# A change to a kernel

A Trainium2 kernel in Tile. Each change is traced through the code before it is run; then its result is given, and at the end why.

## The inputs

From the reference program:

~~~python
D_MODEL = 1024
BATCH = 1
SEQ = 512
DEPTH = 2
N_MIXERS = 2
HEAD_DIM = 64
V_DIM = 2 * HEAD_DIM
N_HEADS = D_MODEL // V_DIM
QK_WIDTH = N_HEADS * 2 * HEAD_DIM
V_WIDTH = N_HEADS * V_DIM
ROT_DIM = HEAD_DIM // 4
ROPE_THETA = 500000.0
Q_BLOCK = 128
CONV_WIDTH = 3
CONV_DIM = D_MODEL
D_FF = 4 * D_MODEL
EPS = 1e-6
N_ATTN = (DEPTH + 1) // 2
N_CONV = DEPTH // 2
kernel_name = "hybrid_diffattn_shortconv_sandwich"
_drawn_inputs = setup_inputs
def setup_inputs(seed: int = 0) -> dict:
    key = jax.random.key(seed)
    ks = jax.random.split(key, 20)
    f32 = jnp.float32
    D = D_MODEL
    def nrm(k, shape, scale):
        return jax.random.normal(k, shape, f32) * scale
    return {
        "x": nrm(ks[0], (BATCH, SEQ, D), 1.0),
        "attn_w_qkv": nrm(ks[1], (N_ATTN, D, 2 * QK_WIDTH + V_WIDTH), D ** -0.5),
        "attn_w_o": nrm(ks[2], (N_ATTN, V_WIDTH, D), V_WIDTH ** -0.5),
        "attn_lambda_q1": nrm(ks[3], (N_ATTN, HEAD_DIM), 0.1),
        "attn_lambda_k1": nrm(ks[4], (N_ATTN, HEAD_DIM), 0.1),
        "attn_lambda_q2": nrm(ks[5], (N_ATTN, HEAD_DIM), 0.1),
        "attn_lambda_k2": nrm(ks[6], (N_ATTN, HEAD_DIM), 0.1),
        "attn_subln_g": 1.0 + nrm(ks[7], (N_ATTN, V_DIM), 0.02),
        "conv_w_in": nrm(ks[8], (N_CONV, D, 3 * CONV_DIM), D ** -0.5),
        "conv_w": nrm(ks[9], (N_CONV, CONV_WIDTH, CONV_DIM), CONV_WIDTH ** -0.5),
        "conv_w_out": nrm(ks[10], (N_CONV, CONV_DIM, D), CONV_DIM ** -0.5),
        "mlp_w_up": nrm(ks[11], (DEPTH, D, D_FF), D ** -0.5),
        "mlp_w_down": nrm(ks[12], (DEPTH, D_FF, D), D_FF ** -0.5),
        "norm_mixer_pre": 1.0 + nrm(ks[13], (DEPTH, D), 0.02),
        "norm_mixer_post": 1.0 + nrm(ks[14], (DEPTH, D), 0.02),
        "norm_mlp_pre": 1.0 + nrm(ks[15], (DEPTH, D), 0.02),
        "norm_mlp_post": 1.0 + nrm(ks[16], (DEPTH, D), 0.02),
    }
def setup_inputs(seed=0):
    import zlib
    import numpy as np
    out = dict(_drawn_inputs(seed))
    spreads = {}
    factors = {'attn_lambda_q2': 64.0,
     'attn_subln_g': 7.956,
     'norm_mlp_pre': 2.735,
     'norm_mlp_post': 3.34,
     'norm_mixer_post': 2.91}
    for name, (base, spread) in spreads.items():
        noise = np.random.default_rng([zlib.crc32(name.encode()), seed]).standard_normal(out[name].shape)
        drawn = base * np.exp(spread * noise) if base else spread * noise
        out[name] = __import__('jax').numpy.asarray(drawn.astype(out[name].dtype))
    for name, factor in factors.items():
        out[name] = (out[name] * factor).astype(out[name].dtype)
    return out
~~~

## The kernel

This version passes the check below.

~~~python
from contextlib import ExitStack
import numpy as np
import concourse.bass as bass
import concourse.tile as tile
from concourse import mybir
from concourse.masks import make_causal_mask, make_identity
from concourse._compat import with_exitstack
F32 = mybir.dt.float32
F32R = mybir.dt.float32r
AF = mybir.ActivationFunctionType
ALU = mybir.AluOpType
AX = mybir.AxisListType
P = 128
T = 512
NB = T // P
D = 1024
KT = D // P
FF = 4 * D
FT = FF // P
H = 8
HD = 64
EPS = 1e-6
LAMBDA_INIT = 0.8 - 0.6 * 1.0
DOWN_GROUPS = (4, 4, 4, 4, 4, 4, 2, 6)
MASKED = -3.0e38
SLOTS = 9
RAWS = 3
@with_exitstack
def trunk(ctx: ExitStack, tc: tile.TileContext, x, xT, w_qk, w_v, w_o, w_in, w_out,
          w_up, w_down, rows, cols, lam4, rope, out):
    nc = tc.nc
    PE, ACT, DVE, POOL = nc.tensor, nc.scalar, nc.vector, nc.gpsimd
    const = ctx.enter_context(tc.tile_pool(name="const", bufs=1))
    wp = ctx.enter_context(tc.tile_pool(name="wp", bufs=SLOTS))
    up_ = ctx.enter_context(tc.tile_pool(name="u", bufs=9))
    st = ctx.enter_context(tc.tile_pool(name="st", bufs=4))
    ps = ctx.enter_context(tc.tile_pool(name="ps", bufs=1, space=bass.MemoryType.PSUM))
    banks = {i: ps.tile([P, 512], F32, name=f"bank{i}") for i in (0, 1, 6, 7)}
    joined = ExitStack()
    ps2 = joined.enter_context(tc.tile_pool(name="ps2", bufs=1, space=bass.MemoryType.PSUM))
    pairs = [ps2.tile([P, 2, 512], F32, name=f"pair{i}") for i in range(2)]
    banks.update({2 + i: pairs[i // 2][:, i % 2, :] for i in range(4)})
    ALL = slice(None)
    def small(name, n=1):
        return st.tile([P, n], F32, tag=f"st{n}", name=name, bufs=12)
    def part(pair, *idx):
        return pair[0][idx], pair[1][idx]
    def mm3(o, a, b, start, stop):
        PE.matmul(o, lhsT=a[0], rhs=b[0], start=start, stop=False)
        PE.matmul(o, lhsT=a[0], rhs=b[1], start=False, stop=False)
        PE.matmul(o, lhsT=a[1], rhs=b[0], start=False, stop=stop)
    def rsqrt(r, ms, eps):
        DVE.tensor_scalar(r, ms, eps, None, op0=ALU.add)
        POOL.tensor_tensor(r, r, mhalf[:, :ms.shape[-1]], op=ALU.pow)
        return r
    due = []
    def after(n, fn):
        due.append([n, fn])
    def step(fn):
        fn()
        for d in due:
            d[0] -= 1
        while due and min(d[0] for d in due) <= 0:
            k = min(range(len(due)), key=lambda i: due[i][0])
            due.pop(k)[1]()
    starts = [sum(DOWN_GROUPS[:g]) for g in range(len(DOWN_GROUPS))]
    group = [list(range(s, s + n)) for s, n in zip(starts, DOWN_GROUPS)]
    conv_order = [8, 16, 0, 9, 17, 1] + [r * KT + ct for ct in range(2, KT) for r in (1, 2, 0)]
    order = [("v", k, w_v[k]) for k in range(KT)]
    order += [(n, h, w_qk[2 * h + i]) for h in range(H) for i, n in enumerate("qk")]
    order += [("wo", k, w_o[k]) for k in range(KT)]
    def mlp_order(l):
        o = [(f"up{l}", i, w_up[l, i]) for i in group[0]]
        for g in range(len(group)):
            if g + 1 < len(group):
                o += [(f"up{l}", i, w_up[l, i]) for i in group[g + 1]]
            o += [(f"dn{l}", i, w_down[l, i]) for i in group[g]]
        return o
    order += mlp_order(0)
    order += [("ci", i, w_in[i]) for i in conv_order]
    order += [("wc", k, w_out[k]) for k in range(KT)]
    order += mlp_order(1)
    place = {(n, i): j for j, (n, i, _) in enumerate(order)}
    raws, units, xts = [], [], []
    n_done = [0]
    def issue():
        while len(raws) < min(len(order), len(units) + RAWS):
            n, i, src = order[len(raws)]
            if n == "v":
                xt = t512(ap, f"xt_{i}", "a", RAWS)
                nc.sync.dma_start(xt, xT[i])
                xts.append(xt)
            raw = wp.tile([P, 1024], F32, tag="raw", name=f"raw_{n}_{i}", bufs=RAWS)
            for s in pieces(len(raws) == 0):
                nc.sync.dma_start(raw[:, s], src[:, s])
            raws.append(raw)
    def pieces(cut):
        return (slice(0, 512), slice(512, 1024)) if cut else (slice(0, 1024),)
    def split_to(j):
        for j_ in range(len(units), min(j + 1, len(order), n_done[0] + SLOTS)):
            n, i, _ = order[j_]
            raw = raws[j_]
            if n == "v":
                split_xT(i)
            hi = wp.tile([P, 1024], F32R, tag="whi", name=f"hi_{n}_{i}")
            lo = wp.tile([P, 1024], F32R, tag="wlo", name=f"lo_{n}_{i}")
            for s in pieces(j_ < 2 or n in "qk"):
                (DVE.tensor_copy if j_ < 1 else ACT.copy)(hi[:, s], raw[:, s])
                DVE.tensor_tensor(lo[:, s], raw[:, s], hi[:, s].bitcast(F32), op=ALU.subtract)
            units.append((hi, lo))
            issue()
    def use(n, i, lead=3):
        j = place[n, i]
        split_to(j + lead)
        assert j < len(units), (n, i)
        return units[j]
    def done(n, i):
        assert place[n, i] == n_done[0], (n, i)
        n_done[0] += 1
    def u_tile(name):
        return (up_.tile([P, T], F32R, tag="u_hi", name=f"{name}_hi"),
                up_.tile([P, T], F32R, tag="u_lo", name=f"{name}_lo"))
    hT = (const.tile([P, KT, T], F32R, name="hT_hi"), const.tile([P, KT, T], F32R, name="hT_lo"))
    acc = const.tile([P, NB, D], F32, name="acc")
    col = const.tile([P, 33], F32, name="col")
    nc.sync.dma_start(col, cols)
    g_pre = col[:, 0:8]
    w_conv = col[:, 9:33].rearrange("p (k c) -> p k c", k=3)
    def split_xT(kt):
        hi, lo, g = hT[0][:, kt, :], hT[1][:, kt, :], g_pre[:, kt:kt + 1]
        ACT.activation(hi, xts[kt], AF.Copy, scale=g)
        DVE.scalar_tensor_tensor(lo, xts[kt], g, hi.bitcast(F32), op0=ALU.mult, op1=ALU.subtract)
    attn = ExitStack()
    ap = attn.enter_context(tc.tile_pool(name="attn", bufs=2))
    ropes = ap.tile([P, 2, 2, T], F32, name="ropes", bufs=1)
    def t512(pool, name, tag, bufs):
        return pool.tile([P, 512], F32, tag=tag, name=name, bufs=bufs)
    issue()
    ident = const.tile([P, P], F32, name="ident")
    make_identity(nc, ident)
    mask = const.tile([P, P], F32, name="mask")
    make_causal_mask(nc, mask, MASKED)
    mhalf = const.tile([P, 4], F32, name="mhalf")
    POOL.memset(mhalf, -0.5)
    ones = const.tile([P, P], F32, name="ones")
    POOL.memset(ones, 1.0)
    g_sub = const.tile([P, 1], F32, name="g_sub")
    DVE.tensor_scalar(g_sub, col[:, 8:9], (1.0 - LAMBDA_INIT) * P ** 0.5, None, op0=ALU.mult)
    ss0 = small("ss0", 4)
    for kt in range(KT):
        w = use("v", kt, lead=1)
        last = kt == KT - 1
        def one(b, n, ai, bi):
            PE.matmul(banks[2 * b + n], lhsT=hT[ai][:, kt, b * P:(b + 1) * P], rhs=w[bi][:, n * 512:(n + 1) * 512],
                      start=kt == 0 and ai + bi == 0, stop=last and ai == 1)
        passes = [(0, 0), (0, 1), (1, 0)]
        if last:
            for b in range(NB):
                for n in range(2):
                    for a in passes:
                        one(b, n, *a)
        else:
            for a in passes:
                for n in range(2):
                    for b in range(NB):
                        one(b, n, *a)
        done("v", kt)
        if kt in (2, 3, 4, 5):
            b = kt - 2
            xb = ap.tile([P, D], F32, tag="p", name=f"xb_{b}")
            nc.sync.dma_start(xb, x[b * P:(b + 1) * P, :])
            after(1, lambda b=b, xb=xb: ACT.activation(xb, xb, AF.Square, scale=D ** -0.5, accum_out=ss0[:, b:b + 1]))
        step(lambda: None)
    for i in range(2):
        nc.sync.dma_start(ropes[:, i], rope)
    r0 = rsqrt(small("r0", 4), ss0, EPS)
    dg = t512(ap, "dg", "c", 2)
    for b in range(NB):
        POOL.tensor_scalar(dg[:, b * P:(b + 1) * P], ident, r0[:, b:b + 1], None, op0=ALU.mult)
    v_sb = acc
    for b in range(NB):
        for n in range(2):
            o = v_sb[:, b, n * 512:(n + 1) * 512]
            if n == 0:
                ACT.activation(o, banks[2 * b + n], AF.Copy, scale=r0[:, b:b + 1])
            else:
                DVE.tensor_scalar(o, banks[2 * b + n], r0[:, b:b + 1], None, op0=ALU.mult)
    def rope_tables():
        r_ps = banks[7]
        for b in range(NB):
            PE.matmul(r_ps[:, b * P:(b + 1) * P], lhsT=ones, rhs=dg[:, b * P:(b + 1) * P], start=True, stop=True)
        for i, sc in enumerate((HD ** -0.5, 1.0)):
            for j in range(2):
                DVE.scalar_tensor_tensor(ropes[:, i, j], r_ps, sc, ropes[:, i, j], op0=ALU.mult, op1=ALU.mult)
    l4 = ap.tile([P, 4, HD], F32, tag="a", name="l4", bufs=3)
    nc.sync.dma_start(l4, lam4.partition_broadcast(P))
    lp = ap.tile([P, 2, HD], F32, tag="aT", name="lp", bufs=2)
    DVE.tensor_tensor(lp, l4[:, 0:4:2, :], l4[:, 1:4:2, :], op=ALU.mult)
    ls = small("ls", 2)
    DVE.tensor_reduce(ls, lp, axis=AX.X, op=ALU.add)
    le = small("le", 2)
    ACT.activation(le, ls, AF.Exp)
    neg_lam = const.tile([P, 1], F32, name="neg_lam")
    DVE.tensor_tensor(neg_lam, le[:, 1:2], le[:, 0:1], op=ALU.subtract)
    DVE.tensor_scalar(neg_lam, neg_lam, -LAMBDA_INIT, None, op0=ALU.add)
    swap = [(j + 8) % 16 if j < 16 else j for j in range(32)]
    qk, oT = {}, {}
    def rotate(i, which, h, p):
        sw = t512(ap, f"sw_{which}{h}", "c", 2)
        DVE.stream_shuffle(sw, p, swap)
        t1 = t512(ap, f"t1_{which}{h}", "d", 2)
        DVE.tensor_tensor(t1, p, ropes[:, i, 0], op=ALU.mult)
        POOL.tensor_tensor(sw, sw, ropes[:, i, 1], op=ALU.mult)
        POOL.tensor_tensor(t1, t1, sw, op=ALU.add)
        hi = ap.tile([P, T], F32R, tag=f"{which}hi", name=f"{which}hi_{h}")
        lo = ap.tile([P, T], F32R, tag=f"{which}lo", name=f"{which}lo_{h}")
        qk[which, h] = hi, lo
        def split():
            ACT.copy(hi, t1)
            DVE.tensor_tensor(lo, t1, hi.bitcast(F32), op=ALU.subtract)
        after(6, split)
    def projections():
        for h in range(H):
            for i, which in enumerate("qk"):
                w = use(which, h, lead=1)
                p = banks[i]
                for kt in range(KT):
                    yield lambda: mm3(p, part(w, ALL, slice(kt * P, (kt + 1) * P)), part(hT, ALL, kt),
                                      kt == 0, kt == KT - 1)
                done(which, h)
                rotate(i, which, h, p)
    def out_projection(name, tiles, ends, runs):
        last = {b: max(r for r, run in enumerate(runs) if run[0] == b) for b in range(NB)}
        left = {k: NB for k in range(KT)}
        for r, (b, bk, ks) in enumerate(runs):
            o = banks[bk], banks[bk + 1]
            for k in ks:
                while k not in tiles or (due and name == "wo" and k == KT - 1):
                    yield lambda: None
                w = use(name, k, lead=2)
                for n in range(2):
                    yield lambda: mm3(o[n], part(tiles[k], ALL, slice(b * P, (b + 1) * P)),
                                      part(w, ALL, slice(n * 512, (n + 1) * 512)), k == 0, k == KT - 1)
                left[k] -= 1
                if left[k] == 0:
                    done(name, k)
            if last[b] == r:
                ends(b, o)
    def wo_end(b, o):
        block_end(f"wo{b}", b, o, norm_rows[0], norm_rows[1], 12)
    def fillers():
        yield from projections()
        yield from out_projection("wo", oT, wo_end, [
            (0, 0, range(6)), (1, 4, range(6)), (0, 0, (6,)), (1, 4, (6,)), (2, 2, range(4)), (0, 0, (7,)),
            (2, 2, (4, 5)), (1, 4, (7,)), (2, 2, (6, 7)), (3, 0, range(KT))])
    unit = {}
    def at(u, stage):
        if 0 <= u < H * NB:
            stage(u)
    def stage_scores(u):
        h, i = divmod(u, NB)
        q, k = qk["q", h], qk["k", h]
        w = (i + 1) * P
        s = pairs[u % 2] if u < 31 else pairs[0]
        for a, b_ in ((0, 0), (0, 1), (1, 0)):
            for c in range(2):
                cr = slice(c * HD, (c + 1) * HD)
                PE.matmul(s[:, c, :max(w, 256)], lhsT=q[a][cr, i * P:(i + 1) * P], rhs=k[b_][cr, :max(w, 256)],
                          start=a + b_ == 0, stop=a == 1)
        nm = small(f"nm_{u}", 2)
        sums = small(f"sums_{u}", 2)
        p = ap.tile([P, 2, T], F32, tag="p", name=f"p_{u}")
        dgl = s[:, :, i * P:w]
        DVE.tensor_tensor(dgl, dgl, mask.unsqueeze(1).broadcast_to([P, 2, P]), op=ALU.add)
        DVE.tensor_reduce(nm, s[:, :, :w], axis=AX.X, op=ALU.max, negate=True)
        unit[u] = s, nm, p, sums
    def stage_exp(u):
        w = (u % NB + 1) * P
        s, nm, p, sums = unit[u]
        for c in range(2):
            ACT.activation(p[:, c, :w], s[:, c, :w], AF.Exp, bias=nm[:, c:c + 1], accum_out=sums[:, c:c + 1])
        unit[u] = p, sums
    def stage_mix(u):
        h, i = divmod(u, NB)
        w = (i + 1) * P
        p, sums = unit[u]
        if i == 0:
            unit["rc", h] = ap.tile([P, 2, NB], F32, tag="rc", name=f"rc_{h}")
            unit["r1", h] = unit["rc", h][:, 0, :]
            unit["ss", h] = ap.tile([P, NB], F32, tag="ss", name=f"ss_{h}")
            unit["f", h] = ap.tile([P, NB], F32, tag="f", name=f"f_{h}")
        rho, rc = small(f"rho_{u}"), unit["rc", h][:, :, i]
        DVE.reciprocal(rc, sums)
        DVE.tensor_scalar(rho, sums[:, 0:1], rc[:, 1:2], neg_lam, op0=ALU.mult, op1=ALU.mult)
        a = t512(ap, f"a_{u}", "a", 3)
        DVE.scalar_tensor_tensor(a[:, :w], p[:, 1, :w], rho, p[:, 0, :w], op0=ALU.mult, op1=ALU.add)
        unit[u] = a
    def stage_turn(u):
        w = (u % NB + 1) * P
        a, t = unit[u], banks[7]
        for j in range(u % NB + 1):
            PE.transpose(t[:, j * P:(j + 1) * P], a[:, j * P:(j + 1) * P], ident)
        aT = t512(ap, f"aT_{u}", "aT", 2)
        ACT.copy(aT[:, :w], t[:, :w])
        unit[u] = aT
    def stage_values(u):
        h, i = divmod(u, NB)
        aT, o = unit.pop(u), banks[6][:, i * P:(i + 1) * P]
        for j in range(i + 1):
            PE.matmul(o, lhsT=aT[:, j * P:(j + 1) * P], rhs=v_sb[:, j, h * P:(h + 1) * P],
                      start=j == 0, stop=j == i)
        sq = ap.tile([P, P], F32, tag="sq", name=f"sq_{u}", bufs=1)
        ACT.activation(sq, o, AF.Square, scale=unit["r1", h][:, i:i + 1], accum_out=unit["ss", h][:, i:i + 1])
    def stage_rms(u):
        h, i = divmod(u, NB)
        rsqrt(unit["f", h][:, i:i + 1], unit["ss", h][:, i:i + 1], P * EPS)
    def stage_norm(u):
        h, i = divmod(u, NB)
        b0, n = (i, 1) if h == H - 1 else (0, NB)
        if b0 + n != i + 1:
            return
        s = slice(b0 * P, (i + 1) * P)
        f, r1 = (unit[t, h][:, b0:i + 1] for t in ("f", "r1"))
        DVE.tensor_tensor(f, f, r1, op=ALU.mult)
        on = t512(ap, f"on_{u}", "d", 2)
        DVE.tensor_tensor(on[:, s].rearrange("p (b e) -> p b e", b=n), banks[6][:, s].rearrange("p (b e) -> p b e", b=n),
                          f.unsqueeze(2).broadcast_to([P, n, P]), op=ALU.mult)
        unit["on", u] = on, s
    def stage_out(u):
        if ("on", u) not in unit:
            return
        h, i = divmod(u, NB)
        on, s = unit.pop(("on", u))
        for b in range(s.start // P, s.stop // P):
            PE.transpose(banks[7][:, b * P:(b + 1) * P], on[:, b * P:(b + 1) * P], ident)
        if s.start == 0:
            unit["oT", h] = u_tile(f"oT_{h}")
        hi, lo = (t[:, s] for t in unit["oT", h])
        ACT.activation(hi, banks[7][:, s], AF.Copy, scale=g_sub)
        DVE.scalar_tensor_tensor(lo, banks[7][:, s], g_sub, hi.bitcast(F32), op0=ALU.mult, op1=ALU.subtract)
        if i == NB - 1:
            oT[h] = unit["oT", h]
    fill = fillers()
    def run(n):
        for _ in range(n):
            fn = next(fill, None)
            if fn is None:
                step(lambda: None)
            else:
                step(fn)
    run(4)
    rope_tables()
    run(18)
    for u in range(H * NB + 4):
        at(u - 2, stage_turn)
        at(u - 1, stage_mix)
        at(u - 3, stage_norm)
        at(u, stage_scores)
        run(1)
        at(u - 2, stage_values)
        at(u - 3, stage_out)
        at(u, stage_exp)
        run(2)
        at(u - 2, stage_rms)
        run(1)
    while due:
        run(1)
    attn.close()
    late = ctx.enter_context(tc.tile_pool(name="late", bufs=2))
    x_sb = late.tile([P, NB, D], F32, name="x_sb", bufs=1)
    def row(i, name):
        r = late.tile([P, D], F32, tag="row", name=name, bufs=2)
        nc.sync.dma_start(r, rows[i:i + 1, :].partition_broadcast(P))
        return r
    def block_end(name, b, halves, g_post, g_next, wait, last=False):
        ss = small(f"ss_{name}", 2)
        mg = []
        for n in range(2):
            junk = t512(late, f"jk_{name}_{n}", "jk", 2)
            ACT.activation(junk, halves[n], AF.Square, scale=D ** -0.5, accum_out=ss[:, n:n + 1])
            if n == 0:
                DVE.tensor_scalar(ss[:, 0:1], ss[:, 0:1], EPS, None, op0=ALU.add)
            m = t512(late, f"mg_{name}_{n}", "mg", 3)
            DVE.tensor_tensor(m, halves[n], g_post[:, n * 512:(n + 1) * 512], op=ALU.mult)
            mg.append(m)
        r = rsqrt(small(f"r_{name}"), ss[:, 1:2], ss[:, 0:1])
        ss2 = small(f"ss2_{name}", 2)
        for n in range(2):
            xn = x_sb[:, b, n * 512:(n + 1) * 512]
            DVE.scalar_tensor_tensor(xn, mg[n], r, xn, op0=ALU.mult, op1=ALU.add)
            if last:
                nc.sync.dma_start(out[b * P:(b + 1) * P, n * 512:(n + 1) * 512], xn)
                continue
            junk = t512(late, f"jk2_{name}_{n}", "jk", 2)
            ACT.activation(junk, xn, AF.Square, scale=D ** -0.5, accum_out=ss2[:, n:n + 1])
            if n == 0:
                DVE.tensor_scalar(ss2[:, 0:1], ss2[:, 0:1], EPS, None, op0=ALU.add)
        if last:
            return
        r2 = rsqrt(small(f"r2_{name}"), ss2[:, 1:2], ss2[:, 0:1])
        hns = []
        for n in range(2):
            hn = t512(late, f"hn_{name}_{n}", "hn", 4)
            DVE.scalar_tensor_tensor(hn, x_sb[:, b, n * 512:(n + 1) * 512], r2, g_next[:, n * 512:(n + 1) * 512],
                                     op0=ALU.mult, op1=ALU.mult)
            hns.append(hn)
        def turn():
            for n in range(2):
                tp = banks[6 + n]
                for j in range(4):
                    PE.transpose(tp[:, j * P:(j + 1) * P], hns[n][:, j * P:(j + 1) * P], ident)
                tpv = tp.rearrange("p (k t) -> p k t", k=4)
                ks, ts = slice(4 * n, 4 * n + 4), slice(b * P, (b + 1) * P)
                ACT.copy(hT[0][:, ks, ts], tpv)
                DVE.tensor_tensor(hT[1][:, ks, ts], tpv, hT[0][:, ks, ts].bitcast(F32), op=ALU.subtract)
        after(wait, turn)
    turn_bank = [0]
    def bank():
        turn_bank[0] += 1
        return banks[(turn_bank[0] - 1) % 6]
    def feature_tiles(name, tiles, finish, halves=False):
        os = [bank() for i in tiles]
        cuts = [slice(0, 256), slice(256, 512)] if halves else [slice(0, 512)]
        for cut in cuts:
            for i, o in zip(tiles, os):
                w = use(name, i)
                for kt in range(KT):
                    step(lambda: mm3(o[:, cut], part(w, ALL, slice(kt * P, (kt + 1) * P)),
                                     part(hT, ALL, kt, cut), kt == 0, kt == KT - 1))
                if cut.stop == T:
                    done(name, i)
                    finish(i, o)
    g_post0 = row(0, "g_post0")
    for b in range(NB):
        nc.sync.dma_start(x_sb[:, b, :], x[b * P:(b + 1) * P, :])
        if b == 0:
            norm_rows = g_post0, row(1, "g_pre1")
    for fn in fill:
        step(fn)
    joined.close()
    ps4 = ctx.enter_context(tc.tile_pool(name="ps4", bufs=1, space=bass.MemoryType.PSUM))
    banks.update({i: ps4.tile([P, 512], F32, name=f"bank{i}") for i in range(2, 6)})
    turn_bank[0] = 2
    def mlp(l, g_post, g_next):
        us = {}
        def finish(i, o):
            sq = t512(late, f"relu_{l}_{i}", "relu", 3)
            ACT.activation(sq, o, AF.Relu)
            ACT.activation(sq, sq, AF.Square)
            u = u_tile(f"u_{l}_{i}")
            DVE.tensor_copy(u[0], sq)
            DVE.tensor_tensor(u[1], sq, u[0].bitcast(F32), op=ALU.subtract)
            us[i] = u
        def up(g):
            if g == 0:
                feature_tiles(f"up{l}", group[0], finish, True)
            else:
                for i in group[g]:
                    feature_tiles(f"up{l}", [i], finish)
        def down(g):
            last = g == len(group) - 1
            for b in range(NB):
                os = []
                for n in range(2):
                    o = bank()
                    for i in group[g]:
                        w = use(f"dn{l}", i)
                        step(lambda: mm3(o, part(us[i], ALL, slice(b * P, (b + 1) * P)),
                                         part(w, ALL, slice(n * 512, (n + 1) * 512)), i == group[g][0], i == group[g][-1]))
                        if (b, n) == (NB - 1, 1):
                            done(f"dn{l}", i)
                    an = acc[:, b, n * 512:(n + 1) * 512]
                    if g == 0:
                        DVE.tensor_copy(an, o)
                    else:
                        DVE.tensor_tensor(an, o, an, op=ALU.add)
                    os.append(an)
                if last:
                    block_end(f"m{l}_{b}", b, os, g_post, g_next, 12, last=l == 1)
        up(0)
        for g in range(len(group)):
            if g + 1 < len(group):
                up(g + 1)
            down(g)
    mlp(0, row(2, "g_post1"), row(3, "g_pre2"))
    zT = {}
    held = {}
    upad = [acc[:, i, 0:T + 2] for i in range(2)]
    for t in upad:
        POOL.memset(t[:, 0:2], 0.0)
    def conv_finish(i, o):
        role, ct = divmod(i, KT)
        if role == 1:
            held["c"] = t512(late, f"c_{ct}", "relu", 3)
            ACT.copy(held["c"], o)
        if role == 2:
            uu = upad[ct % 2]
            DVE.tensor_tensor(uu[:, 2:], o, held["c"], op=ALU.mult)
            y = t512(late, f"y_{ct}", "mg", 3)
            ACT.activation(y, uu[:, 0:T], AF.Copy, scale=w_conv[:, 0, ct:ct + 1])
            for s in (1, 2):
                DVE.scalar_tensor_tensor(y, uu[:, s:s + T], w_conv[:, s, ct:ct + 1], y, op0=ALU.mult, op1=ALU.add)
            held["y"] = y
        if role == 0:
            z = t512(late, f"z_{ct}", "hn", 4)
            DVE.tensor_tensor(z, o, held["y"], op=ALU.mult)
            u = u_tile(f"z_{ct}")
            ACT.copy(u[0], z)
            DVE.tensor_tensor(u[1], z, u[0].bitcast(F32), op=ALU.subtract)
            zT[ct] = u
    feature_tiles("ci", conv_order[:4], conv_finish, True)
    for i in conv_order[4:]:
        feature_tiles("ci", [i], conv_finish)
    g_post, g_next = row(4, "g_post2"), row(5, "g_pre3")
    for fn in out_projection("wc", zT, lambda b, o: block_end(f"wc{b}", b, o, g_post, g_next, 12),
                             [(b, 2 * (b % 3), range(KT)) for b in range(NB)]):
        step(fn)
    turn_bank[0] = 2
    mlp(1, row(6, "g_post3"), None)
def _rope_table():
    half = HD // 8
    pos = np.arange(T, dtype=np.float32)
    inv = np.float32(500000.0) ** (-np.arange(0, 2 * half, 2, dtype=np.float32) / np.float32(2 * half))
    ang = (pos[:, None] * inv[None, :].astype(np.float32)).astype(np.float32)
    c, s = np.cos(ang).astype(np.float32).T, np.sin(ang).astype(np.float32).T
    tab = np.zeros((HD, 2, T), np.float32)
    tab[:, 0] = 1.0
    tab[:half, 0], tab[half:2 * half, 0] = c, c
    tab[:half, 1], tab[half:2 * half, 1] = -s, s
    return np.concatenate([tab, tab], axis=0)
def _feature_tiles(w):
    n = w.shape[1] // P
    return np.ascontiguousarray(w.reshape(KT, P, n, P).transpose(2, 1, 0, 3)).reshape(n, P, KT * P)
def _lay_out(i):
    qkv = i["attn_w_qkv"][0]
    qk = np.stack([qkv[:, :D].reshape(D, H, P), qkv[:, D:2 * D].reshape(D, H, P)], axis=2).reshape(D, 2 * D)
    cols = np.concatenate(
        [i["norm_mixer_pre"][0].reshape(KT, P).T, i["attn_subln_g"][0].reshape(1, P).T]
        + [i["conv_w"][0, k].reshape(KT, P).T for k in range(3)], axis=1)
    rows = np.stack([i["norm_mixer_post"][0], i["norm_mlp_pre"][0], i["norm_mlp_post"][0], i["norm_mixer_pre"][1],
                     i["norm_mixer_post"][1], i["norm_mlp_pre"][1], i["norm_mlp_post"][1]])
    lam4 = np.stack([i[f"attn_lambda_{n}"][0] for n in ("q1", "k1", "q2", "k2")])[None]
    x = i["x"][0]
    return {
        "x": x,
        "xT": np.ascontiguousarray(x.T).reshape(KT, P, T),
        "w_qk": _feature_tiles(qk),
        "w_v": np.ascontiguousarray(qkv[:, 2 * D:]).reshape(KT, P, D),
        "w_o": i["attn_w_o"][0].reshape(KT, P, D),
        "w_in": _feature_tiles(i["conv_w_in"][0]),
        "w_out": i["conv_w_out"][0].reshape(KT, P, D),
        "w_up": np.stack([_feature_tiles(i["mlp_w_up"][l]) for l in range(2)]),
        "w_down": i["mlp_w_down"].reshape(2, FT, P, D),
        "rows": rows,
        "cols": cols,
        "lam4": lam4,
        "rope": _rope_table(),
    }
def kernel(**inputs):
    import concourse.bacc as bacc
    from concourse.bass_utils import run_bass_kernel_spmd
    nc = bacc.Bacc("TRN2", target_bir_lowering=False, num_devices=1, dynamic_dma_scratch_size=1024)
    arrays, args = {}, []
    for name, a in _lay_out({k: np.asarray(v) for k, v in inputs.items()}).items():
        a = np.ascontiguousarray(a)
        arrays[f"in_{name}"] = a
        args.append(nc.dram_tensor(f"in_{name}", a.shape, mybir.dt.from_np(a.dtype), kind="ExternalInput").ap())
    args.append(nc.dram_tensor("out_x", (T, D), F32, kind="ExternalOutput").ap())
    with tile.TileContext(nc) as tc:
        trunk(tc, *args)
    r = run_bass_kernel_spmd(nc, [arrays], core_ids=[0])
    return r.results[0]["out_x"].reshape(1, T, D)
~~~

## The check

Each version is built for the chip and then run in the instruction-level simulator with its race detector on. The run must end, and the outputs must be finite and agree with the reference within bounds. A version can fail by a data race, a semaphore race, a deadlock, NaN or inf, wrong values, a read of memory that it has not written, or a refusal by the build. The simulator fills memory that was never written with NaN and refuses most reads of bytes that still belong to an earlier tile. Tile gives a tile its slot at its first write; tiles of one tag take their slots in the order in which the code first writes them, while other ready work may be reordered; a deadlock over slots is found when the kernel is built. The race detector takes semaphore waits and drains, with what follows from them, as order. Queue order serves between TensorE's matmuls and transposes, except in the row-tile case below; on another engine it does not order a compute instruction's write after an earlier compute instruction's read, whatever the distance. It also counts as data races, when nothing orders them, two engines on one PSUM bank and 32-partition quadrant, reads included; two matmuls from different row tiles of one tiling mode into one bank and quadrant; and two Pool instructions in which different Q7 cores both read or both write the same 16 partitions, the cores being counted from each operand's start partition. A wait on an engine's compute instruction covers its earlier compute instructions. Most reads of SBUF or PSUM bytes last written under another tensor's name are refused, padding included.

## Change 1, to the kernel above

~~~diff
--- before.py
+++ after.py
@@ -21,9 +21,11 @@
 HD = 64
 EPS = 1e-6
 LAMBDA_INIT = 0.8 - 0.6 * 1.0
-DOWN_GROUPS = (4, 4, 4, 4, 4, 4, 2, 6)
+DOWN_GROUPS = (4, 4, 4, 4, 4, 4, 8)
 MASKED = -3.0e38
 SLOTS = 9
+WARM = 9
+HALVED = 6
 RAWS = 3
 @with_exitstack
 def trunk(ctx: ExitStack, tc: tile.TileContext, x, xT, w_qk, w_v, w_o, w_in, w_out,
@@ -56,10 +58,10 @@
     due = []
     def after(n, fn):
         due.append([n, fn])
-    def step(fn):
+    def step(fn, size=1.0):
         fn()
         for d in due:
-            d[0] -= 1
+            d[0] -= size
         while due and min(d[0] for d in due) <= 0:
             k = min(range(len(due)), key=lambda i: due[i][0])
             due.pop(k)[1]()
@@ -69,13 +71,13 @@
     order = [("v", k, w_v[k]) for k in range(KT)]
     order += [(n, h, w_qk[2 * h + i]) for h in range(H) for i, n in enumerate("qk")]
     order += [("wo", k, w_o[k]) for k in range(KT)]
+    mlp_steps = [("up", 0)]
+    for g in range(len(group) - 1):
+        mlp_steps += [("up", g + 1), ("dn", g)] if g + 2 < len(group) else [("dn", g), ("up", g + 1)]
+    mlp_steps += [("dn", len(group) - 1)]
     def mlp_order(l):
-        o = [(f"up{l}", i, w_up[l, i]) for i in group[0]]
-        for g in range(len(group)):
-            if g + 1 < len(group):
-                o += [(f"up{l}", i, w_up[l, i]) for i in group[g + 1]]
-            o += [(f"dn{l}", i, w_down[l, i]) for i in group[g]]
-        return o
+        src = {"up": w_up, "dn": w_down}
+        return [(f"{n}{l}", i, src[n][l, i]) for n, g in mlp_steps for i in group[g]]
     order += mlp_order(0)
     order += [("ci", i, w_in[i]) for i in conv_order]
     order += [("wc", k, w_out[k]) for k in range(KT)]
@@ -88,14 +90,19 @@
             n, i, src = order[len(raws)]
             if n == "v":
                 xt = t512(ap, f"xt_{i}", "a", RAWS)
-                nc.sync.dma_start(xt, xT[i])
                 xts.append(xt)
             raw = wp.tile([P, 1024], F32, tag="raw", name=f"raw_{n}_{i}", bufs=RAWS)
-            for s in pieces(len(raws) == 0):
+            for p in range(2 if len(raws) == 0 else 1):
+                if n == "v":
+                    s = pieces(512, len(raws) == 0)[p]
+                    nc.sync.dma_start(xt[:, s], xT[i][:, s])
+                    if i == p == 0:
+                        nc.sync.dma_start(col, cols)
+                s = pieces(1024, len(raws) == 0)[p]
                 nc.sync.dma_start(raw[:, s], src[:, s])
             raws.append(raw)
-    def pieces(cut):
-        return (slice(0, 512), slice(512, 1024)) if cut else (slice(0, 1024),)
+    def pieces(n, cut):
+        return (slice(0, n // 2), slice(n // 2, n)) if cut else (slice(0, n),)
     def split_to(j):
         for j_ in range(len(units), min(j + 1, len(order), n_done[0] + SLOTS)):
             n, i, _ = order[j_]
@@ -104,7 +111,7 @@
                 split_xT(i)
             hi = wp.tile([P, 1024], F32R, tag="whi", name=f"hi_{n}_{i}")
             lo = wp.tile([P, 1024], F32R, tag="wlo", name=f"lo_{n}_{i}")
-            for s in pieces(j_ < 2 or n in "qk"):
+            for s in pieces(1024, j_ < 2 or n in "qk"):
                 (DVE.tensor_copy if j_ < 1 else ACT.copy)(hi[:, s], raw[:, s])
                 DVE.tensor_tensor(lo[:, s], raw[:, s], hi[:, s].bitcast(F32), op=ALU.subtract)
             units.append((hi, lo))
@@ -123,27 +130,31 @@
     hT = (const.tile([P, KT, T], F32R, name="hT_hi"), const.tile([P, KT, T], F32R, name="hT_lo"))
     acc = const.tile([P, NB, D], F32, name="acc")
     col = const.tile([P, 33], F32, name="col")
-    nc.sync.dma_start(col, cols)
     g_pre = col[:, 0:8]
     w_conv = col[:, 9:33].rearrange("p (k c) -> p k c", k=3)
     def split_xT(kt):
-        hi, lo, g = hT[0][:, kt, :], hT[1][:, kt, :], g_pre[:, kt:kt + 1]
-        ACT.activation(hi, xts[kt], AF.Copy, scale=g)
-        DVE.scalar_tensor_tensor(lo, xts[kt], g, hi.bitcast(F32), op0=ALU.mult, op1=ALU.subtract)
+        g = g_pre[:, kt:kt + 1]
+        for s in pieces(T, kt == 0):
+            hi, lo = hT[0][:, kt, s], hT[1][:, kt, s]
+            ACT.activation(hi, xts[kt][:, s], AF.Copy, scale=g)
+            DVE.scalar_tensor_tensor(lo, xts[kt][:, s], g, hi.bitcast(F32), op0=ALU.mult, op1=ALU.subtract)
     attn = ExitStack()
     ap = attn.enter_context(tc.tile_pool(name="attn", bufs=2))
     ropes = ap.tile([P, 2, 2, T], F32, name="ropes", bufs=1)
     def t512(pool, name, tag, bufs):
         return pool.tile([P, 512], F32, tag=tag, name=name, bufs=bufs)
     issue()
+    ones = const.tile([P, P], F32, name="ones")
+    DVE.memset(ones, 1.0)
+    ACT.copy(st.tile([P, 1], F32, name="first"), ones[:, 0:1])
+    for _ in range(WARM):
+        PE.matmul(banks[7][:, :P], lhsT=ones, rhs=ones, start=True, stop=True)
     ident = const.tile([P, P], F32, name="ident")
     make_identity(nc, ident)
     mask = const.tile([P, P], F32, name="mask")
     make_causal_mask(nc, mask, MASKED)
     mhalf = const.tile([P, 4], F32, name="mhalf")
     POOL.memset(mhalf, -0.5)
-    ones = const.tile([P, P], F32, name="ones")
-    POOL.memset(ones, 1.0)
     g_sub = const.tile([P, 1], F32, name="g_sub")
     DVE.tensor_scalar(g_sub, col[:, 8:9], (1.0 - LAMBDA_INIT) * P ** 0.5, None, op0=ALU.mult)
     ss0 = small("ss0", 4)
@@ -214,11 +225,11 @@
         POOL.tensor_tensor(t1, t1, sw, op=ALU.add)
         hi = ap.tile([P, T], F32R, tag=f"{which}hi", name=f"{which}hi_{h}")
         lo = ap.tile([P, T], F32R, tag=f"{which}lo", name=f"{which}lo_{h}")
-        qk[which, h] = hi, lo
         def split():
+            qk[which, h] = hi, lo
             ACT.copy(hi, t1)
             DVE.tensor_tensor(lo, t1, hi.bitcast(F32), op=ALU.subtract)
-        after(6, split)
+        after(5, split)
     def projections():
         for h in range(H):
             for i, which in enumerate("qk"):
@@ -229,6 +240,7 @@
                                       kt == 0, kt == KT - 1)
                 done(which, h)
                 rotate(i, which, h, p)
+    opened = []
     def out_projection(name, tiles, ends, runs):
         last = {b: max(r for r, run in enumerate(runs) if run[0] == b) for b in range(NB)}
         left = {k: NB for k in range(KT)}
@@ -245,9 +257,11 @@
                 if left[k] == 0:
                     done(name, k)
             if last[b] == r:
+                while not opened:
+                    yield lambda: None
                 ends(b, o)
     def wo_end(b, o):
-        block_end(f"wo{b}", b, o, norm_rows[0], norm_rows[1], 12)
+        block_end(f"wo{b}", b, o, norm_rows[0], norm_rows[1], 18)
     def fillers():
         yield from projections()
         yield from out_projection("wo", oT, wo_end, [
@@ -372,32 +386,29 @@
         r = late.tile([P, D], F32, tag="row", name=name, bufs=2)
         nc.sync.dma_start(r, rows[i:i + 1, :].partition_broadcast(P))
         return r
-    def block_end(name, b, halves, g_post, g_next, wait, last=False):
-        ss = small(f"ss_{name}", 2)
+    def block_end(name, b, parts, g_post, g_next, wait, last=False, cuts=(slice(0, 512), slice(512, 1024))):
+        def mean_square(srcs, tag):
+            ss = [small(f"{tag}_{name}_{n}") for n in range(len(srcs))]
+            for n, src in enumerate(srcs):
+                junk = late.tile([P, 512], F32, tag="jk", name=f"jk{tag}_{name}_{n}")
+                ACT.activation(junk[:, :src.shape[-1]], src, AF.Square, scale=D ** -0.5, accum_out=ss[n])
+                if n < len(srcs) - 1:
+                    DVE.tensor_scalar(ss[n], ss[n], EPS if n == 0 else ss[n - 1], None, op0=ALU.add)
+            return rsqrt(small(f"r{tag}_{name}"), ss[-1], ss[-2])
         mg = []
-        for n in range(2):
-            junk = t512(late, f"jk_{name}_{n}", "jk", 2)
-            ACT.activation(junk, halves[n], AF.Square, scale=D ** -0.5, accum_out=ss[:, n:n + 1])
-            if n == 0:
-                DVE.tensor_scalar(ss[:, 0:1], ss[:, 0:1], EPS, None, op0=ALU.add)
-            m = t512(late, f"mg_{name}_{n}", "mg", 3)
-            DVE.tensor_tensor(m, halves[n], g_post[:, n * 512:(n + 1) * 512], op=ALU.mult)
+        for n, (p, c) in enumerate(zip(parts, cuts)):
+            m = t512(late, f"mg_{name}_{n}", "mg", 3)[:, :c.stop - c.start]
+            DVE.tensor_tensor(m, p, g_post[:, c], op=ALU.mult)
             mg.append(m)
-        r = rsqrt(small(f"r_{name}"), ss[:, 1:2], ss[:, 0:1])
-        ss2 = small(f"ss2_{name}", 2)
-        for n in range(2):
-            xn = x_sb[:, b, n * 512:(n + 1) * 512]
-            DVE.scalar_tensor_tensor(xn, mg[n], r, xn, op0=ALU.mult, op1=ALU.add)
+        r = mean_square(parts, "a")
+        for m, c in zip(mg, cuts):
+            xn = x_sb[:, b, c]
+            DVE.scalar_tensor_tensor(xn, m, r, xn, op0=ALU.mult, op1=ALU.add)
             if last:
-                nc.sync.dma_start(out[b * P:(b + 1) * P, n * 512:(n + 1) * 512], xn)
-                continue
-            junk = t512(late, f"jk2_{name}_{n}", "jk", 2)
-            ACT.activation(junk, xn, AF.Square, scale=D ** -0.5, accum_out=ss2[:, n:n + 1])
-            if n == 0:
-                DVE.tensor_scalar(ss2[:, 0:1], ss2[:, 0:1], EPS, None, op0=ALU.add)
+                nc.sync.dma_start(out[b * P:(b + 1) * P, c], xn)
         if last:
             return
-        r2 = rsqrt(small(f"r2_{name}"), ss2[:, 1:2], ss2[:, 0:1])
+        r2 = mean_square([x_sb[:, b, c] for c in cuts], "b")
         hns = []
         for n in range(2):
             hn = t512(late, f"hn_{name}_{n}", "hn", 4)
@@ -426,7 +437,8 @@
                 w = use(name, i)
                 for kt in range(KT):
                     step(lambda: mm3(o[:, cut], part(w, ALL, slice(kt * P, (kt + 1) * P)),
-                                     part(hT, ALL, kt, cut), kt == 0, kt == KT - 1))
+                                     part(hT, ALL, kt, cut), kt == 0, kt == KT - 1),
+                         (cut.stop - cut.start) / 512)
                 if cut.stop == T:
                     done(name, i)
                     finish(i, o)
@@ -435,6 +447,7 @@
         nc.sync.dma_start(x_sb[:, b, :], x[b * P:(b + 1) * P, :])
         if b == 0:
             norm_rows = g_post0, row(1, "g_pre1")
+    opened.append(True)
     for fn in fill:
         step(fn)
     joined.close()
@@ -453,35 +466,39 @@
             us[i] = u
         def up(g):
             if g == 0:
-                feature_tiles(f"up{l}", group[0], finish, True)
-            else:
-                for i in group[g]:
+                feature_tiles(f"up{l}", range(HALVED), finish, True)
+            for i in group[g]:
+                if i >= HALVED:
                     feature_tiles(f"up{l}", [i], finish)
         def down(g):
             last = g == len(group) - 1
             for b in range(NB):
-                os = []
-                for n in range(2):
-                    o = bank()
+                if last and l == 1 and b == NB - 1:
+                    runs = [[slice(0, 512)], [slice(512, 768)], [slice(768, 1024)]]
+                elif last:
+                    runs = [[slice(0, 512), slice(512, 1024)]]
+                else:
+                    runs = [[slice(0, 512)], [slice(512, 1024)]]
+                for run in runs:
+                    os = [bank() for c in run]
                     for i in group[g]:
                         w = use(f"dn{l}", i)
-                        step(lambda: mm3(o, part(us[i], ALL, slice(b * P, (b + 1) * P)),
-                                         part(w, ALL, slice(n * 512, (n + 1) * 512)), i == group[g][0], i == group[g][-1]))
-                        if (b, n) == (NB - 1, 1):
+                        for c, o in zip(run, os):
+                            step(lambda: mm3(o[:, :c.stop - c.start], part(us[i], ALL, slice(b * P, (b + 1) * P)),
+                                             part(w, ALL, c), i == group[g][0], i == group[g][-1]))
+                        if b == NB - 1 and run is runs[-1]:
                             done(f"dn{l}", i)
-                    an = acc[:, b, n * 512:(n + 1) * 512]
-                    if g == 0:
-                        DVE.tensor_copy(an, o)
-                    else:
-                        DVE.tensor_tensor(an, o, an, op=ALU.add)
-                    os.append(an)
+                    for c, o in zip(run, os):
+                        a, o = acc[:, b, c], o[:, :c.stop - c.start]
+                        if g == 0:
+                            DVE.tensor_copy(a, o)
+                        else:
+                            DVE.tensor_tensor(a, o, a, op=ALU.add)
                 if last:
-                    block_end(f"m{l}_{b}", b, os, g_post, g_next, 12, last=l == 1)
-        up(0)
-        for g in range(len(group)):
-            if g + 1 < len(group):
-                up(g + 1)
-            down(g)
+                    cuts = [c for run in runs for c in run]
+                    block_end(f"m{l}_{b}", b, [acc[:, b, c] for c in cuts], g_post, g_next, 18, last=l == 1, cuts=cuts)
+        for n, g in mlp_steps:
+            (up if n == "up" else down)(g)
     mlp(0, row(2, "g_post1"), row(3, "g_pre2"))
     zT = {}
     held = {}
@@ -508,11 +525,11 @@
             ACT.copy(u[0], z)
             DVE.tensor_tensor(u[1], z, u[0].bitcast(F32), op=ALU.subtract)
             zT[ct] = u
-    feature_tiles("ci", conv_order[:4], conv_finish, True)
-    for i in conv_order[4:]:
+    feature_tiles("ci", conv_order[:HALVED], conv_finish, True)
+    for i in conv_order[HALVED:]:
         feature_tiles("ci", [i], conv_finish)
     g_post, g_next = row(4, "g_post2"), row(5, "g_pre3")
-    for fn in out_projection("wc", zT, lambda b, o: block_end(f"wc{b}", b, o, g_post, g_next, 12),
+    for fn in out_projection("wc", zT, lambda b, o: block_end(f"wc{b}", b, o, g_post, g_next, 18),
                              [(b, 2 * (b % 3), range(KT)) for b in range(NB)]):
         step(fn)
     turn_bank[0] = 2
~~~

### Trace

1. The diff, in order.
 - Constants: `DOWN_GROUPS` ends in 8; `WARM` and `HALVED` are new.
 - `step` takes a size.
 - `mlp_steps` reorders weight use (tags whi, wlo, raw, u_hi, u_lo).
 - `issue` halves the first xt DMA and moves the `col` DMA inside; `pieces` takes a width; `split_xT` halves kt 0.
 - `ones` moves to `DVE.memset`. There is a new `first` tile in `st`, and nine warm matmuls into bank 7.
 - `rotate` publishes `qk` inside `split`, with delay 5.
 - `opened` gates `ends`; turn waits become 18.
 - `block_end` is rewritten (tags st1, jk, mg, `cuts`).
 - `feature_tiles` passes a size; `up`, `down` and the conv head use `HALVED` and runs of column cuts.

2. Start-up DMAs. On the first call `len(raws) == 0` holds for both p, because `raws.append(raw)` follows the loop. The DMAs are xt[0:256], col, raw[0:512], xt[256:512], raw[512:1024]. For later v units p is 0 only and `pieces(512, False)[0]` is the full 0:512. `col` is created above the `issue()` call, and `pieces` is defined by then. `split_xT(0)` covers 0:256 and 256:512; every other kt covers all 512. So every byte of hT and col is written before use.

3. Warm-up. `DVE.memset(ones, 1.0)` precedes both the ACT copy and the matmuls. They are 128x128 fp32 into `banks[7][:, :P]`, start and stop set. The next writer of bank 7 is the v matmul b=3, n=1 at kt 0 with `start=True`. Does the leftover matter? A starting matmul clears the bank's written bits and overwrites, and both writers are TensorE, whose matmuls the Trainium skill's PSUM page says land in issue order. `rope_tables` reads the same `ones`, still 1.0.

4. Space, in bytes per partition at 32-byte padding.
 - const: 32768+16384+160+512+512+32+512+32+32 = 50944.
 - wp: 12288+36864+36864 = 86016. u: 36864.
 - st: 3×384 plus 4×32 for `first` = 1280.
 - attn: ropes 8192, a 6144, p 8192, c, d, aT 12288, q/k splits 16384, sq 512, small 192 = 51904.
 - The sum is 227008. The limit is about 228,200, so about 1,200 bytes remain. The late pool needs 49152, below attn.

5. `qk` published late. Is the key present at `stage_scores(4h)`? The k projection of head h ends at step 16h+16. `rotate` runs while step 16h+17 is fetched, so delay 5 fires after step 16h+21. Scores for u=4h come after step 22+16h (22 steps run before the loop, four per unit). For h=0 that is 21 against 22; for h=7, 133 against 134. Present by one step each time.

6. `opened`. Fill steps total 22+36·4 = 166. Projections take 128, then the wo runs take 12, 12, 2, 2, 8, reaching step 164. Steps 165 and 166 are block 0's k=7, and the generator resumes only later. If it did resume early it would yield empty steps; `opened.append(True)` comes after `late`, `norm_rows` and the x_sb loads. Banks 4 and 5 are first used by wo at step 141, after `stage_exp(29)`; u=31 uses pair 0, and wo takes banks 2, 3 at step 157. Those positions do not move.

7. Wait 18 in wo. Could three blocks hold six `hn` tiles against 4 slots? Ends of blocks 0, 1 and 2 look only 6 and 4 steps apart. However, `(due and name == "wo" and k == KT - 1)` yields empty steps until `due` drains before each k=7. So block 0's turn is emitted before block 1's k=7, and so on; two `hn` tiles are live. Closed by that line.

8. Turns against the halved head. The first cut is 6·8 steps of 0.5, which is 24. Block 3's turn (18) fires after half-step 36 of 48, before cut 256:512 reads blocks 2 and 3. The first cut reads blocks 0 and 1. After wo both are turned. After wc and after `down(6)` of layer 0 each block is 16 steps apart, so block 1 has had 32 steps and block 2 needs 4 more half-steps. At a block's end only its predecessor is pending, giving 4 `hn` tiles in 4 slots. z tiles come in the second cut, after block 3's transposes.

9. Weight order. Seven groups give up0, up1, dn0, up2, dn1, ..., up5, dn4, dn5, up6, dn6, and `mlp_order` and the execution share the list. `up(0)` runs tiles 0–5; `up(1)` runs only 6 and 7; `done` therefore goes 0..7 in place order. At tile 5 the split cap is n_done+9, so 6 weights are held and j=5 is available. In dn6 eight weights are held at once, within 9. The u tiles peak at 8 (up5 with group 4 live; up6 alone after dn5), within 9. Conv head: 8, 16, 0, 9, 17, 1 is exactly `conv_order`, and finish runs c, y, z per channel.

10. Banks. Six accumulators rotate modulo 6: from `turn_bank` 2 they are 2, 3, 4, 5, 0, 1. Turns use 6 and 7. No bank carries two open groups, and the halved cuts finish one column group before the next starts. Restarting a bank clears bits, not the first half's data.

11. `down`. For the last group `[bank(), bank()]` gives two distinct banks. For layer 1, b=3, the cuts 0:512, 512:768 and 768:1024 cover 1024, each 256-wide sum in its own bank. `done` fires only in `run is runs[-1]` at b=3, ordered by i. The lambdas run at once, so rebinding c and o is harmless. The acc adds cover all columns before `block_end` reads them.

12. `mean_square`. With two parts: ss0+EPS, then ss1+ss0 in `rsqrt`. With three: ss1 += ss0 (EPS included once), then ss2+ss1. The scalars are [P, 1] fp32, like `rho`. Tag st1 takes at most 6 tiles per block of 12 slots, all consumed within the block. mg takes 3 of 3 in the last block, with block 2's tiles already consumed by its earlier `xn` updates. `junk[:, :256]` is never read back.

13. No fault emerges. The riskiest new access is the second halved cut reading hT block 3, closed by 24 units of steps against `after(wait, turn)` with 18; next is the space margin of about 1,200 bytes. The forecast is a pass.

Verdict before the run: it passes the check (chance of passing: 88 in 100).

### Result

The version passed the check.

## Why change 1 passed

A near version read memory that it had not written, or went out of bounds:

~~~text
RuntimeError: Attempt to read data for sbuf tensor khi_0_539 (id: 79) accessed memory that's uninitialized
~~~

From that version to this one:

~~~diff
--- before.py
+++ after.py
@@ -226,9 +226,9 @@
         hi = ap.tile([P, T], F32R, tag=f"{which}hi", name=f"{which}hi_{h}")
         lo = ap.tile([P, T], F32R, tag=f"{which}lo", name=f"{which}lo_{h}")
-        qk[which, h] = hi, lo
         def split():
+            qk[which, h] = hi, lo
             ACT.copy(hi, t1)
             DVE.tensor_tensor(lo, t1, hi.bitcast(F32), op=ALU.subtract)
-        after(8, split)
+        after(5, split)
     def projections():
         for h in range(H):
~~~

The easiest place to break is the order in which the code emits the key split and the first scores. `rotate` only queues the writes of `hi` and `lo` through `after`; `step` counts the delay down. Head 0's k projection takes steps 9 to 16, so `rotate` runs while step 17 is fetched. With `after(5, split)` the writes are emitted at the end of step 21. `run(4)` and `run(18)` make 22 steps before `stage_scores(0)`. For head 7 the figures are 133 and 134.

In the near version `after(8, split)` puts head 0's key split at the end of step 24, two steps after the scores. Its `qk[which, h] = hi, lo` stood outside `split`, so the lookup succeeded and returned tiles with no writer yet. That matches the message, which names `khi_0`. The q split, queued at step 9, was out by step 16 even with 8, so the query side was safe.

The deciding rule comes from the code and the message: Tile orders a read only after writes already traced, and the simulator refuses most reads of bytes never written, this matmul's among them. The delay of 6 in the kernel before this change fired at step 22, just in time. Moving the `qk` line into `split` adds a second guard: a late split would then meet a missing key in Python (not run).

On a chip. No chip run of this version is shown, and a pass in the simulator leaves that open.

The trace in hindsight. The forecast was right. Step 5 decided it: it compared the step at which the k split fires with the step of the scores, 21 against 22 for head 0 and 133 against 134 for head 7, and both recount. The pass settles for the build and the simulator the doubts over the about 1,200 bytes left beside the attention pool, the four `hn` slots under a wait of 18, and the halved cuts with six tiles. The trace ranked the hT read as riskiest, while the near version failed at the place that step 5 had closed with a margin of one step.

To carry over. When a change alters the delay of a deferred write or the place where its tile is published, count the steps until the write is emitted and until the first reader is emitted, for the first and last head: here a delay above 6 puts the reader first.
